# A change to a kernel

A Trainium2 kernel in Tile. Each change is traced through the code before it is run; then its result is given, and at the end why.

## The inputs

From the reference program:

~~~python
D_MODEL = 1024
BATCH = 1
SEQ = 256
DEPTH = 2
DEC_BATCH = 8
DEC_SEQ = 4
PAST_LEN = 2048
PAGE_SIZE = 128
HEAD_DIM = 128
DN_HEADS = 4
DN_DK = HEAD_DIM
DN_DV = HEAD_DIM
DN_QKV = 2 * DN_HEADS * DN_DK + DN_HEADS * DN_DV
CONV_W = 4
RET_HEADS = 4
RET_DK = HEAD_DIM
RET_DV = HEAD_DIM
RET_WIDTH = RET_HEADS * RET_DV
ROPE_BASE = 10000.0
ML_HEADS = 4
ML_DK = HEAD_DIM
ML_DV = HEAD_DIM
ML_WIDTH = ML_HEADS * ML_DV
D_FF = 4 * D_MODEL
CHUNK = 64
DEEPNORM_ALPHA = (2 * DEPTH) ** 0.25
DEEPNORM_BETA = (8 * DEPTH) ** -0.25
LN_EPS = 1e-5
RMS_EPS = 1e-6
PROJ_SIZES = (DN_QKV, DN_HEADS * DN_DV, DN_HEADS, DN_HEADS,
              RET_HEADS * RET_DK, RET_HEADS * RET_DK, RET_WIDTH, RET_WIDTH,
              ML_HEADS * ML_DK, ML_HEADS * ML_DK, ML_WIDTH, ML_WIDTH, ML_HEADS, ML_HEADS,
              3 * D_MODEL)
PROJ_WIDTH = sum(PROJ_SIZES)
kernel_name = 'hybrid_deltanet_retention_mlstm_step'
~~~

The reference program's inputs, by name, type and shape:

~~~text
x_prompt: float32 [1, 256, 1024]
x_sample: float32 [8, 4, 1024]
state_dn_conv: float32 [2, 8, 3, 1536]
state_dn_S: float32 [2, 8, 4, 128, 128]
state_ret_R: float32 [2, 8, 4, 128, 128]
state_ml_C: float32 [2, 8, 4, 128, 128]
state_ml_n: float32 [2, 8, 4, 128]
state_ml_m: float32 [2, 8, 4]
w_in: float32 [2, 1024, 9232]
dn_conv_w: float32 [2, 4, 1536]
dn_A_log: float32 [2, 4]
dn_dt_bias: float32 [2, 4]
dn_norm_w: float32 [2, 128]
ml_i_bias: float32 [2, 4]
ml_f_bias: float32 [2, 4]
ml_norm_w: float32 [2, 512]
w_br_a: float32 [2, 512, 1024]
w_br_b: float32 [2, 512, 1024]
w_br_c: float32 [2, 512, 1024]
w_out: float32 [2, 1024, 1024]
ln1_g: float32 [2, 1024]
ln1_b: float32 [2, 1024]
w_ff1: float32 [2, 1024, 4096]
w_ff2: float32 [2, 4096, 1024]
ln2_g: float32 [2, 1024]
ln2_b: float32 [2, 1024]
~~~

## The kernel

This version passes the check below. Parts that the changes do not touch are left out, as marked.

~~~python
import math
from contextlib import ExitStack
import numpy as np
import concourse.bass as bass
import concourse.tile as tile
from concourse import mybir
from concourse._compat import with_exitstack
F32 = mybir.dt.float32
F32R = mybir.dt.float32r
BF16 = mybir.dt.bfloat16
I32 = mybir.dt.int32
AF = mybir.ActivationFunctionType
ALU = mybir.AluOpType
AX = mybir.AxisListType
PSUM = bass.MemoryType.PSUM
DRAM = bass.MemoryType.DRAM
P = 128
D = 1024
T = 288
TP = 256
NB = 8
NS = 4
H = 4
L = 2
DFF = 4096
ALPHA = (2 * L) ** 0.25
LN_EPS = 1e-5
RMS_EPS = 1e-6
PAST = 2048
BIG = 1e30
SEG = {}
# ... lines 32 to 37 left out
CVW = 315
SB0 = 259
CONST = {}
_W = 0
# ... lines 42 to 46 left out
CONST_W = _W
def host_consts():
    c = np.zeros((P, CONST_W), np.float32)
    def put(n, a):
        o, s = CONST[n]
        c[:, o:o + s] = a
# ... lines 53 to 55 left out
    pos = np.concatenate([np.arange(TP), np.tile(PAST + np.arange(NS), NB)]).astype(np.float32)
    ang = (pos[:, None] * inv[None, :]).astype(np.float32).astype(np.float64)
    cs, sn = np.cos(ang).T, np.sin(ang).T
# ... lines 59 to 73 left out
    same = (hh[:, None] == hh[None, :]) & (bb[:, None] == bb[None, :])
# ... lines 75 to 123 left out
    return c, m.reshape(P, -1), sel, lgam, np.eye(P, dtype=np.float32), np.tile(np.eye(16, dtype=np.float32).reshape(1, 256), (72, 1))
def const_arrays():
    c, m, sel, _, eye, eye16 = host_consts()
    return {"c_f32": c, "c_msk": m, "c_sel": sel, "c_id": eye, "c_eye": eye16}
@with_exitstack
def tile_trunk(ctx, tc, a, dbg=None, nlayers=L):
    nc = tc.nc
    GAM4 = host_consts()[3]
    V, S, G, PE, SP = nc.vector, nc.scalar, nc.gpsimd, nc.tensor, nc.sync
    def pool(name, bufs, **k):
        return ctx.enter_context(tc.tile_pool(name=name, bufs=bufs, **k))
    cp = pool("cp", 1)
    wp = pool("wp", 3)
    xp = pool("xp", 1)
    bp = pool("bp", 16)
    sp = pool("sp", 3)
    rp = pool("rp", 9)
    hp = pool("hp", 5)
    kp = pool("kp", 1)
    pmm = pool("pmm", 3, space=PSUM)
# ... lines 144 to 146 left out
    def nm(s):
        cnt[0] += 1
        return f"{s}_{cnt[0]}"
    def B(name, dt=F32):
        return bp.tile([P, 1260], dt, tag="B", name=nm(name))
    def u9(tl):
        return tl[:, :1152].rearrange("p (u s) -> p u s", s=P)
    def h4(tl):
        return tl[:, :1152].rearrange("p (h t) -> p h t", t=T)
    def HT(name, dt=F32):
        return hp.tile([P, 512], dt, tag="H", name=nm(name))
    def R(name, dt=F32):
        return rp.tile([P, T], dt, tag="R", name=nm(name))
    def PX(name):
        return pmx.tile([P, 512], F32, tag="px", name=nm(name))
    def PM(name):
        return pmm.tile([P, 512], F32, tag="pm", name=nm(name))
    def K(name, *shape, dt=F32, bufs=None):
        kw = {} if bufs is None else {"bufs": bufs}
        return kp.tile([P] + list(shape), dt, tag=name, name=nm(name), **kw)
    def D_(name, ap):
        if dbg is not None:
            dbg(name, ap)
    ident = cp.tile([P, P], F32, name="ident")
# ... lines 171 to 179 left out
    cst = cp.tile([P, CONST_W], F32, name="cst")
    def C(n):
        o, s_ = CONST[n]
        return cst[:, o:o + s_]
    msk = cp.tile([P, 7, P], BF16, name="msk")
    sel = cp.tile([P, 8], F32R, name="sel")
    ones = cp.tile([P, P], F32, name="ones")
    V.memset(ones, 1.0 / 128.0)
    RB = cp.tile([P, T], F32R, name="RB")
    G.memset(RB.bitcast(F32), 0.0)
    vec = cp.tile([P, L, 112], F32, name="vec")
    gbias = cp.tile([P, L, 2], F32, name="gbias")
    G.memset(gbias, 0.0)
    mrow = cp.tile([P, L, NB], F32, name="mrow")
    G.memset(mrow, 0.0)
    VOFF = {}
    def load_consts():
        S.dma_start(cst, a["c_f32"])
        G.dma_start(msk, a["c_msk"].rearrange("p (m s) -> p m s", s=P))
        selr = K("selr", 8)
        S.dma_start(selr, a["c_sel"])
        V.tensor_copy(sel, selr)
    def load_vecs(l):
        st = HT(f"vst{l}")
# ... lines 204 to 218 left out
        ps = PX("vps")
        PE.transpose(ps[:, :r], st[:r, 0:P], ident[:r, :r])
        V.tensor_copy(vec[:, l, :r], ps[:, :r])
    def VEC(l, n_, i):
        return vec[:, l, VOFF[n_] + i:VOFF[n_] + i + 1]
    def split(dst_h, dst_l, src, scale=None):
        if scale is None:
            S.copy(dst_h, src)
            V.tensor_tensor(dst_l, src, dst_h.bitcast(F32), op=ALU.subtract)
        else:
            S.activation(dst_h, src, AF.Copy, scale=scale)
            V.scalar_tensor_tensor(dst_l, src, scale, dst_h.bitcast(F32), op0=ALU.mult, op1=ALU.subtract)
    def stream(W, r0, KT, c0, ncols):
        CW = 2048 // KT
        SW = 1024 // KT
        for c in range(c0, c0 + ncols, CW):
            raw = wp.tile([P, KT, CW], F32, tag="wr", name=nm("wr"))
            SP.dma_start(raw, W[r0:r0 + KT * P, c:c + CW].rearrange("(k p) c -> p k c", p=P))
            for s_ in range(0, CW, SW):
                hi = wp.tile([P, KT, SW], F32R, tag="wh", name=nm("wh"), bufs=2)
                lo = wp.tile([P, KT, SW], F32R, tag="wl", name=nm("wl"), bufs=2)
# ... lines 240 to 243 left out
    def mm3(ps, hi, lo, xh, xl, start=True, stop=True):
        KT = len(xh)
        for k in range(KT):
            PE.matmul(ps, hi[:, k, :], xh[k], start=start and k == 0, stop=False)
            PE.matmul(ps, hi[:, k, :], xl[k], start=False, stop=False)
            PE.matmul(ps, lo[:, k, :], xh[k], start=False, stop=stop and k == KT - 1)
    def rsqrt(out, x, shape):
        f = (lambda n_: R(n_) if shape[0] == T else K(n_, *shape))
        y, t_ = f("rsy"), f("rst")
        V.tensor_scalar(y.bitcast(I32), x.bitcast(I32), 1, None, op0=ALU.logical_shift_right)
        V.tensor_scalar(y.bitcast(I32), y.bitcast(I32), -1, 0x5F1FFFF9, op0=ALU.mult, op1=ALU.add)
        V.tensor_tensor(t_, y, y, op=ALU.mult)
        V.tensor_tensor(t_, t_, x, op=ALU.mult)
        V.tensor_scalar(t_, t_, -0.703952253, 0.703952253 * 2.38924456, op0=ALU.mult, op1=ALU.add)
        V.tensor_tensor(y, y, t_, op=ALU.mult)
        V.tensor_tensor(t_, y, y, op=ALU.mult)
        V.tensor_tensor(t_, t_, x, op=ALU.mult)
        u_ = f("rsu")
        V.tensor_scalar(u_, t_, 0.375, -1.25, op0=ALU.mult, op1=ALU.add)
        V.tensor_tensor(u_, u_, t_, op=ALU.mult)
        V.scalar_tensor_tensor(out, u_, 1.875, y, op0=ALU.add, op1=ALU.mult)
    def bc(col, n):
        return col.unsqueeze(2).to_broadcast([col.shape[0], col.shape[1], n])
    def bcm(m, n):
        return m.unsqueeze(1).to_broadcast([P, n, m.shape[1]])
    GRP = ((0, 4), (4, 8), (8, 9))
    def transpose9(src_p, src_s, evac):
        for g, (u0, u1) in enumerate(GRP):
            ps = PX("tp")
            for u in range(u0, u1):
                src = src_p(u // 4, u % 4) if u < 8 else src_s
                PE.transpose(ps[:, (u - u0) * P:(u - u0 + 1) * P], src, ident)
            evac(u0, u1, ps[:, :(u1 - u0) * P].rearrange("p (u s) -> p u s", s=P))
    def sumsq(dst, src9):
        sq = u9(B("sq"))
        S.activation(sq, src9, AF.Square)
        V.tensor_reduce(dst, sq, axis=AX.X, op=ALU.add)
    XF = xp.tile([P, 8, T], F32, tag="XF", name=nm("XF"))
    XH = xp.tile([P, 8, T], F32R, tag="XH", name=nm("XH"))
    XL = xp.tile([P, 8, T], F32R, tag="XL", name=nm("XL"))
    for f in range(8):
        ps = PX("xps")
# ... lines 286 to 294 left out
    for l in range(nlayers):
# ... lines 296 to 298 left out
        def proj(seg, n, fn):
            for j, hi, lo in stream(w_in, 0, 8, SEG[seg], n):
                ps = PM("pj")
                mm3(ps[:, :T], hi, lo, xh, xl)
                fn(j, ps[:, :T])
# ... lines 304 to 306 left out
        gwh = wp.tile([P, 8, P], F32R, tag="wh", name=nm("gwh"), bufs=2)
        gwl = wp.tile([P, 8, P], F32R, tag="wl", name=nm("gwl"), bufs=2)
# ... lines 309 to 312 left out
        ps = PM("gt")
        mm3(ps[:, :T], gwh, gwl, xh, xl)
        GT = R("GT")
# ... lines 316 to 325 left out
        U = R("U")
        V.tensor_scalar(U, GT, C("sgn"), None, op0=ALU.mult)
        E_ = R("E")
        S.activation(E_, U, AF.Abs)
        S.activation(E_, E_, AF.Exp, scale=-1.0)
        den = R("den")
        V.tensor_scalar(den, E_, 2.0, None, op0=ALU.add)
        V.reciprocal(den, den)
        V.tensor_tensor(E_, E_, den, op=ALU.mult)
        s2 = den
        V.tensor_tensor(s2, E_, E_, op=ALU.mult)
# ... lines 337 to 340 left out
        V.scalar_tensor_tensor(pl, pl, 1.0, E_, op0=ALU.add, op1=ALU.mult)
        V.tensor_scalar(U, U, 0.0, None, op0=ALU.max)
        V.scalar_tensor_tensor(U, pl, 2.0, U, op0=ALU.mult, op1=ALU.add)
        V.tensor_scalar(U, U, sc, None, op0=ALU.mult)
        CS = R("CS")
        V.tensor_tensor_scan(CS, C("rm"), U, 0.0, op0=ALU.mult, op1=ALU.add)
        Fr, gc = CS[32:36], CS[64:68]
        IT = R("IT")
# ... lines 349 to 360 left out
        LB = R("LB")
        def s84(ap):
            return ap[:, TP:T].rearrange("p (b t) -> p b t", t=NS)
# ... lines 364 to 392 left out
        ps = PX("dec")
        PE.matmul(ps[:, :64], ones, dr.rearrange("p i b h -> p (i b h)"), start=True, stop=True)
        DEC = K("DEC", 2, 32)
        V.tensor_scalar(DEC.rearrange("p i x -> p (i x)"), ps[:, :64], 128.0, None, op0=ALU.mult)
        COL = K("COL", 8, 9)
        ps = PX("colp")
# ... lines 399 to 405 left out
        ps = PX("cols")
# ... lines 407 to 413 left out
        EC = K("EC", 6, 9)
        S.activation(EC, COL[:, 2:8, :], AF.Exp)
        beta, acol, gcol = COL[:, 0, :], COL[:, 1, :], COL[:, 2, :]
        egc, emm, egl, ekw, ews = EC[:, 0, :], EC[:, 1, :], EC[:, 3, :], EC[:, 4, :], EC[:, 5, :]
        cd = K("cd", 3, 9)
        ngc, hb, be = cd[:, 0, :], cd[:, 1, :], cd[:, 2, :]
        V.tensor_scalar(ngc, gcol, -1.0, None, op0=ALU.mult)
        V.tensor_scalar(hb, beta, 0.5, None, op0=ALU.mult)
        V.tensor_tensor(be, beta, egc, op=ALU.mult)
        D_(f"COL{l}", COL)
        D_(f"EC{l}", EC)
        conv = {}
        def conv_group(gi, seg):
            CV = B("CV")
# ... lines 428 to 436 left out
            def ev(j, ps):
                S.copy(cv[:, j, 3:SB0], ps[:, :TP])
                S.copy(cvs[:, j, :, 3:7], ps[:, TP:T].rearrange("p (b t) -> p b t", t=NS))
            proj(seg, 512, ev)
            ncv = K("ncv", 4, 27)
# ... lines 442 to 444 left out
            for j in range(4):
                PE.transpose(ps[:27, j * P:(j + 1) * P], ncv[:, j, :], ident)
            nco = HT("nco")
            S.copy(nco[:27, :], ps[:27, :])
            G.dma_start(a["p_dn_conv"][l, 0][:, gi * 512:(gi + 1) * 512], nco[0:3, :])
            G.dma_start(a["s_dn_conv"][l].rearrange("b j c -> (b j) c")[:, gi * 512:(gi + 1) * 512], nco[3:27, :])
            CO = B("CO")
            co = CO[:, :4 * CVW].rearrange("p (h w) -> p h w", w=CVW)
            n = CVW - 3
            V.memset(co[:, :, n:CVW], 0.0)
            for j in range(4):
                S.activation(co[:, j, :n], cv[:, j, 0:n], AF.Copy, scale=VEC(l, "dn_conv_w", gi * 4 + j))
                for w in range(1, 4):
                    V.scalar_tensor_tensor(co[:, j, :n], cv[:, j, w:w + n], VEC(l, "dn_conv_w", 12 * w + gi * 4 + j),
                                           co[:, j, :n], op0=ALU.mult, op1=ALU.add)
            S.activation(CV, CO, AF.Tanh, scale=0.5)
            V.scalar_tensor_tensor(CO, CV, 1.0, CO, op0=ALU.add, op1=ALU.mult)
            cs_ = K(f"cs{gi}", H, NB, NS, bufs=1)
            S.copy(cs_, co[:, :, SB0:SB0 + 56].rearrange("p h (b w) -> p h b w", w=7)[:, :, :, 0:NS])
            conv[seg] = (co, cs_.rearrange("p h b t -> p (h b t)"))
        ssqk = K("ssqk", 2, 9)
        conv_group(1, "dk")
        conv_group(2, "dv")
        conv_group(0, "dq")
        co, cs_ = conv["dk"]
        KR = u9(B("KR"))
        transpose9(lambda c, h: co[:, h, c * P:(c + 1) * P], cs_, lambda u0, u1, ps: S.copy(KR[:, u0:u1], ps))
        sumsq(ssqk[:, 1], KR)
        rqk = K("rqk", 2, 9)
        V.tensor_scalar(ssqk[:, 1], ssqk[:, 1], 4.0 * RMS_EPS, None, op0=ALU.add)
        rsqrt(rqk[:, 1], ssqk[:, 1], [9])
        KH = KR
        V.tensor_tensor(KH, KR, bc(rqk[:, 1], P), op=ALU.mult)
        KT_ = u9(B("KT"))
        transpose9(lambda c, h: KH[:, c * 4 + h], KH[:, 8], lambda u0, u1, ps: S.copy(KT_[:, u0:u1], ps))
        D_(f"KH{l}", KH)
        def rowmask(base, m, c, fresh_mask=True):
            ps = PX("rm")
            if m is not None:
                PE.matmul(ps, msk[:, 0, :], bcm(msk[:, m, :], 4), start=True, stop=False)
            for h in range(H):
                PE.matmul(ps[:, h * P:(h + 1) * P], sel[:, base + h:base + h + 1].to_broadcast([P, P]), RB[:, c * P:(c + 1) * P],
                          start=m is None and h == 0, stop=h == 3)
            return ps.rearrange("p (h t) -> p h t", t=P)
        def rowmask_s(base, m):
            ps = PX("rms")
            PE.matmul(ps[:, :P], msk[:, 0, :], msk[:, m, :], start=True, stop=False)
            for h in range(H):
                PE.matmul(ps[:, 32 * h:32 * h + 32], sel[:, base + h:base + h + 1].to_broadcast([P, P]), RB[:, TP:T], start=False, stop=h == 3)
            return ps[:, :P]
        E2, E1 = u9(B("E2")), u9(B("E1"))
        egl1 = K("egl1", H)
        for c in range(2):
            ps = rowmask(0, 1, c)
            for h in range(H):
                S.activation(E2[:, 4 * c + h], ps[:, h, :], AF.Exp, bias=ngc[:, 4 * c + h:4 * c + h + 1])
            if c == 1:
                S.activation(egl1, ps[:, :, P - 1], AF.Exp)
            ps = rowmask(0, 2, c)
            for h in range(H):
                S.activation(E1[:, 4 * c + h], ps[:, h, :], AF.Exp, bias=gcol[:, 4 * c + h:4 * c + h + 1], scale=-1.0)
        ps = rowmask_s(0, 4)
        S.activation(E2[:, 8], ps, AF.Exp, bias=ngc[:, 8:9])
        ps = rowmask_s(0, 5)
        S.activation(E1[:, 8], ps, AF.Exp, bias=gcol[:, 8:9], scale=-1.0)
        G.tensor_tensor(E1, E1, bc(beta, P), op=ALU.mult)
        MM = E1
        for u0, u1 in GRP:
            ps = PX("G")
            for u in range(u0, u1):
                PE.matmul(ps[:, (u - u0) * P:(u - u0 + 1) * P], KT_[:, u], KT_[:, u], start=True, stop=True)
            V.tensor_tensor(MM[:, u0:u1], E1[:, u0:u1], ps[:, :(u1 - u0) * P].rearrange("p (u s) -> p u s", s=P),
                            op=ALU.mult)
        D_(f"M{l}", MM)
        md = dp.tile([P, 9, P], F32, tag=f"md{l}", name=f"md{l}")
        qd = dp.tile([8, 16, 9, 16], F32, tag=f"qd{l}", name=f"qd{l}")
        SP.dma_start(md, MM)
        MC = R("MC")[:, :256].rearrange("p (i j) -> p i j", j=16)
        XC = R("XC")[:, :256].rearrange("p (i j) -> p i j", j=16)
        SP.dma_start(XC[:72].rearrange("p i j -> p (i j)"), a["c_eye"])
        for b in range(8):
            SP.dma_start(MC[9 * b:9 * b + 9], md[16 * b:16 * b + 16, :, 16 * b:16 * b + 16].rearrange("i u j -> u i j"))
        TC = R("TC")
        for j in range(15):
            n = 15 - j
            tv = TC[:72, :n * (j + 1)].rearrange("p (i j) -> p i j", j=j + 1)
            V.tensor_tensor(tv, MC[:72, j + 1:16, j:j + 1].to_broadcast([72, n, j + 1]),
                            XC[:72, j:j + 1, 0:j + 1].to_broadcast([72, n, j + 1]), op=ALU.mult)
            V.tensor_tensor(XC[:72, j + 1:16, 0:j + 1], XC[:72, j + 1:16, 0:j + 1], tv, op=ALU.subtract)
        for b in range(8):
            SP.dma_start(qd[b].rearrange("i u j -> u i j"), XC[9 * b:9 * b + 9])
        qc = R("qc")[:, :144].rearrange("p (u j) -> p u j", j=16)
        SP.dma_start(qc, qd.rearrange("b i u j -> (b i) u j"))
        QL = u9(B("QL"))
        G.tensor_tensor(QL.rearrange("p u (k j) -> p u k j", j=16), qc.unsqueeze(2).to_broadcast([P, 9, 8, 16]),
                        C("cm16").rearrange("p (k j) -> p k j", j=16).unsqueeze(1).to_broadcast([P, 9, 8, 16]),
                        op=ALU.mult)
        Q16 = u9(B("Q16"))
        V.transpose(Q16, QL)
        E32 = B("E32")[:, :1024].rearrange("p (u s) -> p u s", s=P)
        G.tensor_tensor(E32, MM[:, :8], bcm(C("m32"), 8), op=ALU.mult)
        E128 = MM
        G.tensor_tensor(E128[:, :8], MM[:, :8], bcm(C("m128"), 8), op=ALU.mult)
        def mm4(name, lhs, rhs, u0=0, u1=4):
            ps = PX(name)
            for u in range(u0, u1):
                PE.matmul(ps[:, (u - u0) * P:(u - u0 + 1) * P], lhs(u), rhs(u), start=True, stop=True)
            return ps[:, :(u1 - u0) * P].rearrange("p (u s) -> p u s", s=P)
        Wt = E32
        for c in range(2):
            u0, u1 = 4 * c, 4 * c + 4
            ps = mm4("W", lambda u: E32[:, u], lambda u: Q16[:, u], u0, u1)
            S.copy(Wt[:, u0:u1], ps)
            ps = mm4("Q32", lambda u: QL[:, u], lambda u: Wt[:, u], u0, u1)
            V.tensor_tensor(Q16[:, u0:u1], Q16[:, u0:u1], ps, op=ALU.subtract)
        NT = E32
        for c in range(2):
            u0, u1 = 4 * c, 4 * c + 4
            ps = mm4("NT", lambda u: E128[:, u], lambda u: Q16[:, u], u0, u1)
            S.copy(NT[:, u0:u1], ps)
        co_v, cs_v = conv["dv"]
        R9 = u9(B("R9"))
        transpose9(lambda c, h: co_v[:, h, c * P:(c + 1) * P], cs_v,
                   lambda u0, u1, ps: V.tensor_tensor(R9[:, u0:u1], ps, bc(hb[:, u0:u1], P), op=ALU.mult))
        co_q, cs_q = conv["dq"]
        QS = u9(B("QS"))
        transpose9(lambda c, h: co_q[:, h, c * P:(c + 1) * P], cs_q,
                   lambda u0, u1, ps: S.activation(QS[:, u0:u1], ps, AF.Square))
        V.tensor_reduce(ssqk[:, 0], QS, axis=AX.X, op=ALU.add)
        V.tensor_scalar(ssqk[:, 0], ssqk[:, 0], 4.0 * RMS_EPS, None, op0=ALU.add)
        rsqrt(rqk[:, 0], ssqk[:, 0], [9])
        V.tensor_scalar(rqk[:, 0], rqk[:, 0], float(P) ** -0.5, None, op0=ALU.mult)
        for c in range(2):
            ps = mm4("KQ", lambda u: KT_[:, u], lambda u: co_q[:, u % 4, c * P:(c + 1) * P], 4 * c, 4 * c + 4)
            V.tensor_tensor(E2[:, 4 * c:4 * c + 4], E2[:, 4 * c:4 * c + 4], ps, op=ALU.mult)
        ps = PX("KQs")
        PE.matmul(ps[:, :P], KT_[:, 8], cs_q, start=True, stop=True)
        V.tensor_tensor(E2[:, 8], E2[:, 8], ps[:, :P], op=ALU.mult)
        PT = E2
        KP = KH
        G.tensor_tensor(KP, KH, bc(egl, P), op=ALU.mult)
        OT = u9(B("OT"))
        def solve(c, R0):
            u0, u1 = 4 * c, 4 * c + 4
            ps = mm4("V0", lambda u: Q16[:, u], lambda u: R0[:, u - u0], u0, u1)
            V0 = HT("V0").rearrange("p (u s) -> p u s", s=P)
            S.copy(V0, ps)
            X = V0
            for it in range(3):
                ps = mm4("X", lambda u: NT[:, u], lambda u: X[:, u - u0], u0, u1)
                Xn = HT("X").rearrange("p (u s) -> p u s", s=P)
                V.tensor_tensor(Xn, V0, ps, op=ALU.subtract)
                X = Xn
            return X
        X0 = solve(0, R9[:, 0:4])
        ps = mm4("S1", lambda u: KP[:, u], lambda u: X0[:, u])
        S1 = HT("S1").rearrange("p (u s) -> p u s", s=P)
        S.copy(S1, ps)
        ps = mm4("O0", lambda u: PT[:, u], lambda u: X0[:, u])
        S.copy(OT[:, 0:4], ps)
        ps = mm4("kS", lambda u: KT_[:, 4 + u], lambda u: S1[:, u])
        tmp = HT("tmp").rearrange("p (u s) -> p u s", s=P)
        V.tensor_tensor(tmp, ps, bc(be[:, 4:8], P), op=ALU.mult)
        V.tensor_tensor(R9[:, 4:8], R9[:, 4:8], tmp, op=ALU.subtract)
        ps = mm4("qS", lambda u: co_q[:, u, P:TP], lambda u: S1[:, u])
        qs_ = HT("qs").rearrange("p (u s) -> p u s", s=P)
        V.tensor_tensor(qs_, ps, bc(egc[:, 4:8], P), op=ALU.mult)
        X1 = solve(1, R9[:, 4:8])
        ps = mm4("O1", lambda u: PT[:, 4 + u], lambda u: X1[:, u])
        V.tensor_tensor(OT[:, 4:8], qs_, ps, op=ALU.add)
        ps = mm4("S2", lambda u: KP[:, 4 + u], lambda u: X1[:, u])
        S2 = HT("S2").rearrange("p (u s) -> p u s", s=P)
        for h in range(H):
            V.scalar_tensor_tensor(S2[:, h], S1[:, h], egl1[:, h:h + 1], ps[:, h], op0=ALU.mult, op1=ALU.add)
        G.dma_start(a["p_dn_S"][l, 0].rearrange("h k v -> k h v"), S2)
        def qmask(qs_ap):
            m_ = B("qm")[:, :1024].rearrange("p (h b t) -> p h b t", h=H, b=NB)
            q4 = qs_ap.rearrange("p (h t) -> p h t", h=H)
            for h in range(H):
                G.tensor_tensor(m_[:, h], q4[:, h:h + 1, :].to_broadcast([P, NB, 32]),
                                C("ohr").rearrange("p (b t) -> p b t", b=NB), op=ALU.mult)
            return m_
        def load_state(name, q):
            t_ = sp.tile([P, 8, P], F32, tag="S", name=nm("S"))
            SP.dma_start(t_, a[name][l][2 * q:2 * q + 2].rearrange("b h k v -> k (b h) v"))
            return t_
        def cross(ps, qm, st, q, w=P):
            for i in range(8):
                b, h = 2 * q + i // 4, i % 4
                PE.matmul(ps[32 * h:32 * h + 32, :w], qm[:, h, b, :], st[:, i, :] if w == P else st(b, h),
                          start=b == 0, stop=b == NB - 1, tile_position=(0, 32 * h))
        def vexp(v):
            vh = K("vh", P, dt=F32R)
            vl = K("vl", P, dt=F32R)
            split(vh, vl, v)
            r_ = []
            for x_ in (vh, vl):
                m_ = B("vx", F32R)[:, :1024].rearrange("p (b v) -> p b v", b=NB)
                G.tensor_tensor(m_, x_.bitcast(F32).unsqueeze(1).to_broadcast([P, NB, P]), bc(C("ohc"), P), op=ALU.mult)
                r_.append(m_)
            return r_
        def kexp(k_):
            kh = K("vh", P, dt=F32R)
            kl = K("vl", P, dt=F32R)
            split(kh, kl, k_)
            r_ = []
            for x_ in (kh, kl):
                m_ = HT("kx", F32R).rearrange("p (h k) -> p h k", h=H)
                G.tensor_tensor(m_, x_.bitcast(F32).unsqueeze(1).to_broadcast([P, H, P]), bc(C("ohh"), P), op=ALU.mult)
                r_.append(m_)
            return r_
        def update(st, q, kx, vx, dec, out):
            if not isinstance(dec, list):
                G.tensor_tensor(st, st, bc(dec[:, 8 * q:8 * q + 8], P), op=ALU.mult)
            s4 = st.rearrange("p (b h) v -> p b h v", h=H)
            for hh in range(2):
                ps = PX("up")
                for h in (2 * hh, 2 * hh + 1):
                    o_ = ps[:, (h % 2) * TP:(h % 2) * TP + TP]
                    for i, (k_, v_) in enumerate(((0, 0), (1, 0), (0, 1))):
                        PE.matmul(o_, kx[k_][:, h, :], vx[v_][:, 2 * q:2 * q + 2, :], start=i == 0, stop=i == 2)
                pv = ps.rearrange("p (h b v) -> p b h v", b=2, v=P)
                for h in (2 * hh, 2 * hh + 1):
                    if isinstance(dec, list):
                        V.scalar_tensor_tensor(s4[:, :, h, :], s4[:, :, h, :], dec[h], pv[:, :, h % 2, :],
                                               op0=ALU.mult, op1=ALU.add)
                if not isinstance(dec, list):
                    hs = s4[:, :, 2 * hh:2 * hh + 2, :]
                    V.tensor_tensor(hs, hs, pv, op=ALU.add)
            G.dma_start(out[2 * q:2 * q + 2].rearrange("b h k v -> k (b h) v"), st)
        km = qmask(KT_[:, 8])
        qm = qmask(cs_q)
        psk, psq = PX("kSs"), PX("qSs")
        for q in range(4):
            st = load_state("state_dn_S", q)
            cross(psk, km, st, q)
            cross(psq, qm, st, q)
        ps = psk
        t1 = K("smp", P, bufs=3)
        V.tensor_scalar(t1, ps[:, :P], be[:, 8:9], None, op0=ALU.mult)
        V.tensor_tensor(R9[:, 8], R9[:, 8], t1, op=ALU.subtract)
        t2 = K("smp", P, bufs=3)
        S.activation(t2, psq[:, :P], AF.Copy, scale=egc[:, 8:9])
        ps = PX("Xs")
        PE.matmul(ps[:, :P], Q16[:, 8], R9[:, 8], start=True, stop=True)
        Xs = K("smp", P, bufs=3)
        S.copy(Xs, ps[:, :P])
        ps = PX("Os")
        PE.matmul(ps[:, :P], PT[:, 8], Xs, start=True, stop=True)
        V.tensor_tensor(OT[:, 8], t2, ps[:, :P], op=ALU.add)
        vx, kx = vexp(Xs), kexp(KP[:, 8, :])
        for q in range(4):
            st = load_state("state_dn_S", q)
            update(st, q, kx, vx, DEC[:, 0], a["s_dn_S"][l])
        D_(f"OT{l}", OT)
        OBs = []
        def finish(OT, sig, gate, w):
            ss = K("fss", 9)
            sumsq(ss, OT)
            if sig is not None:
                V.tensor_tensor(ss, ss, sig, op=ALU.mult)
                V.tensor_tensor(ss, ss, sig, op=ALU.mult)
            V.tensor_scalar(ss, ss, 1.0 / P, RMS_EPS, op0=ALU.mult, op1=ALU.add)
            r_ = K("fr", 9)
            rsqrt(r_, ss, [9])
            if sig is not None:
                V.tensor_tensor(r_, r_, sig, op=ALU.mult)
            V.tensor_scalar(r_, r_, 0.5, None, op0=ALU.mult)
            G.tensor_tensor(OT, OT, bc(r_, P), op=ALU.mult)
            OB = gate
            def ev(u0, u1, ps):
                if u0 < 8:
                    t0 = (u0 // 4) * P
                    o_, g_ = OB[:, :, t0:t0 + P], gate[:, :, t0:t0 + P]
                    p_ = ps
                else:
                    o_, g_ = OB[:, :, TP:T], gate[:, :, TP:T]
                    p_ = ps.rearrange("p u (h t) -> p (u h) t", t=32)
                if w is not None:
                    V.scalar_tensor_tensor(o_, p_, w, g_, op0=ALU.mult, op1=ALU.mult)
                else:
                    V.tensor_tensor(o_, p_, g_, op=ALU.mult)
            transpose9(lambda c, h: OT[:, c * 4 + h], OT[:, 8], ev)
            OBs.append(OB)
        def silu_gate(seg):
            ZG = h4(B("ZG"))
            def ev(j, ps):
                S.activation(ZG[:, j, :], ps, AF.Tanh, scale=0.5)
                V.scalar_tensor_tensor(ZG[:, j, :], ZG[:, j, :], 1.0, ps, op0=ALU.add, op1=ALU.mult)
            proj(seg, 512, ev)
            return ZG
        zg = silu_gate("z")
        finish(OT, rqk[:, 0], zg, VEC(l, "dn_norm_w", 0))
        def tproj(seg, scale=None):
            X_ = h4(B(seg))
            def ev(j, ps):
                if scale is None:
                    S.copy(X_[:, j, :], ps)
                else:
                    S.activation(X_[:, j, :], ps, AF.Copy, scale=scale)
            proj(seg, 512, ev)
            return X_
        def sample_of(X_, name):
            s_ = K(name, H, 32, bufs=1)
            V.tensor_copy(s_, X_[:, :, TP:T])
            return s_.rearrange("p h t -> p (h t)")
        def rotary(seg):
            X_ = tproj(seg)
            Y_ = h4(B("rot"))
            SP.dma_start(Y_[0:64], X_[64:128])
            SP.dma_start(Y_[64:128], X_[0:64])
            V.tensor_tensor(X_, X_, bcm(C("cos"), 4), op=ALU.mult)
            G.tensor_tensor(Y_, Y_, bcm(C("sin"), 4), op=ALU.mult)
            V.tensor_tensor(X_, X_, Y_, op=ALU.add)
            return X_
        rq = rotary("rq")
        rqs = sample_of(rq, "cs0")
        rk = rotary("rk")
        rks = sample_of(rk, "cs1")
        RK = u9(B("RK"))
        transpose9(lambda c, h: rk[:, h, c * P:(c + 1) * P], rks,
                   lambda u0, u1, ps: V.tensor_tensor(RK[:, u0:u1], ps, bc(C("kdec")[:, u0:u1], P), op=ALU.mult))
        def blocks3(kt, ks, qt, qs, evac):
            for i, (s_, t_) in enumerate(((0, 0), (1, 1), (0, 1))):
                evac(i, mm4("sc", lambda u: kt[:, u, s_ * P:(s_ + 1) * P], lambda u: qt[:, u, t_ * P:(t_ + 1) * P]))
            ps = PX("scs")
            PE.matmul(ps[:, :P], ks, qs, start=True, stop=True)
            evac(3, ps[:, :P].unsqueeze(1))
        RP = [HT("RP").rearrange("p (u s) -> p u s", s=P) for _ in range(3)] + [K("RPs", 1, P)]
# ... lines 774 to 778 left out
        RV = u9(B("RV"))
        transpose9(lambda c, h: rv[:, h, c * P:(c + 1) * P], rvs, lambda u0, u1, ps: S.copy(RV[:, u0:u1], ps))
        OR = u9(B("OR"))
        ps = mm4("o0", lambda u: RP[0][:, u], lambda u: RV[:, u])
        S.copy(OR[:, 0:4], ps)
        ps = PX("o1")
        for h in range(H):
            PE.matmul(ps[:, h * P:(h + 1) * P], RP[2][:, h], RV[:, h], start=True, stop=False)
            PE.matmul(ps[:, h * P:(h + 1) * P], RP[1][:, h], RV[:, 4 + h], start=False, stop=True)
        S.copy(OR[:, 4:8], ps.rearrange("p (u s) -> p u s", s=P))
        ps = PX("R2")
        for h in range(H):
            for c in range(2):
                PE.matmul(ps[:, h * P:(h + 1) * P], RK[:, 4 * c + h], RV[:, 4 * c + h], start=c == 0, stop=c == 1)
        ro = HT("ro").rearrange("p (u s) -> p u s", s=P)
        S.copy(ro, ps.rearrange("p (u s) -> p u s", s=P))
        G.dma_start(a["p_ret_R"][l, 0].rearrange("h k v -> k h v"), ro)
        qm = qmask(rqs)
        vx, kx = vexp(RV[:, 8]), kexp(RK[:, 8])
        ps = PX("rcr")
        for q in range(4):
            st = load_state("state_ret_R", q)
            cross(ps, qm, st, q)
            update(st, q, kx, vx, GAM4, a["s_ret_R"][l])
        t2 = K("smp", P, bufs=3)
        S.activation(t2, ps[:, :P], AF.Copy, scale=C("qdec"))
        ps = PX("ros")
        PE.matmul(ps[:, :P], RP[3][:, 0], RV[:, 8], start=True, stop=True)
        V.tensor_tensor(OR[:, 8], t2, ps[:, :P], op=ALU.add)
        D_(f"OR{l}", OR)
        gg = silu_gate("rg")
        finish(OR, None, gg, None)
        mq = tproj("mq")
        mqs = sample_of(mq, "cs0")
        mk = tproj("mk", scale=float(P) ** -0.5)
        mks = sample_of(mk, "cs1")
        MK = u9(B("MK"))
        transpose9(lambda c, h: mk[:, h, c * P:(c + 1) * P], mks,
                   lambda u0, u1, ps: V.tensor_tensor(MK[:, u0:u1], ps, bc(ekw[:, u0:u1], P), op=ALU.mult))
        MP = [HT("MP").rearrange("p (u s) -> p u s", s=P) for _ in range(3)] + [K("MPs", 1, P)]
        for i, (s_, t_, m) in enumerate(((0, 0, 3), (1, 1, 3), (0, 1, None))):
            ps = rowmask(4, m, t_)
            for h in range(H):
                S.activation(MP[i][:, h], ps[:, h], AF.Exp, bias=acol[:, 4 * s_ + h:4 * s_ + h + 1], scale=-1.0)
        ps = rowmask_s(4, 6)
        S.activation(MP[3][:, 0], ps, AF.Exp, bias=acol[:, 8:9], scale=-1.0)
        blocks3(mk, mks, mq, mqs, lambda i, ps: V.tensor_tensor(MP[i], MP[i], ps, op=ALU.mult))
        mv = tproj("mv")
        mvs = sample_of(mv, "cs2")
        MV = u9(B("MV"))
        transpose9(lambda c, h: mv[:, h, c * P:(c + 1) * P], mvs, lambda u0, u1, ps: S.copy(MV[:, u0:u1], ps))
        OM = u9(B("OM"))
        dn = K("dn", 9)
        one1 = ones[:, 0:1]
        psd = PX("den")
        ps = mm4("m0", lambda u: MP[0][:, u], lambda u: MV[:, u])
        S.copy(OM[:, 0:4], ps)
        ps = PX("m1")
# ... lines 837 to 845 left out
        ps = PX("C2")
# ... lines 847 to 874 left out
        qm = qmask(mqs)
        vx, kx = vexp(MV[:, 8]), kexp(MK[:, 8])
        ps = PX("mcr")
# ... lines 878 to 881 left out
        t2 = K("smp", P, bufs=3)
        S.activation(t2, ps[:, :P], AF.Copy, scale=ews[:, 8:9])
        psq = PX("qn")
        for q in range(4):
            cross(psq, qm, lambda b, h: n0[:, b * 4 + h:b * 4 + h + 1], q, w=1)
        t3 = K("t3", 1)
        V.tensor_scalar(t3, psq[:, 0:1], ews[:, 8:9], None, op0=ALU.mult)
        ps = PX("mos")
        PE.matmul(ps[:, :P], MP[3][:, 0], MV[:, 8], start=True, stop=True)
        V.tensor_tensor(OM[:, 8], t2, ps[:, :P], op=ALU.add)
        PE.matmul(psd[:, 8:9], MP[3][:, 0], one1, start=True, stop=True)
        V.tensor_scalar(dn, psd[:, 0:9], 128.0, None, op0=ALU.mult)
        V.tensor_tensor(dn[:, 8:9], dn[:, 8:9], t3, op=ALU.add)
        S.activation(dn, dn, AF.Abs)
        V.tensor_tensor(dn, dn, emm, op=ALU.max)
        V.reciprocal(dn, dn)
        D_(f"OM{l}", OM)
        D_(f"dn{l}", dn)
        MG = h4(B("mgate"))
        def ev_mo(j, ps):
            S.activation(MG[:, j, :], ps, AF.Tanh, scale=0.5)
            V.tensor_scalar(MG[:, j, :], MG[:, j, :], 1.0, VEC(l, "ml_norm_w", j), op0=ALU.add, op1=ALU.mult)
        proj("mo", 512, ev_mo)
        finish(OM, dn, MG, None)
        MG_ = [h4(B("mg")) for _ in range(2)]
        for bi, wn in enumerate(("w_br_a", "w_br_b", "w_br_c")):
            OH, OL = h4(B("OH", F32R)), h4(B("OL", F32R))
            split(OH, OL, OBs[bi])
            TG = [h4(B("tg")) for _ in range(2)]
            for j, hi, lo in stream(w_in, 0, 8, SEG["g"] + bi * D, D):
                ps = PM("pg")
                mm3(ps[:, :T], hi, lo, xh, xl)
                S.activation(TG[j // 4][:, j % 4, :], ps[:, :T], AF.Tanh, scale=0.5)
            for j, hi, lo in stream(a[wn][l], 0, 4, 0, D):
                ps = PM("br")
                mm3(ps[:, :T], hi, lo, [OH[:, k, :] for k in range(4)], [OL[:, k, :] for k in range(4)])
                gt = TG[j // 4][:, j % 4, :]
                mg = MG_[j // 4][:, j % 4, :]
                if bi == 0:
                    V.scalar_tensor_tensor(mg, gt, 1.0, ps[:, :T], op0=ALU.add, op1=ALU.mult)
                else:
                    V.scalar_tensor_tensor(gt, gt, 1.0, ps[:, :T], op0=ALU.add, op1=ALU.mult)
                    G.tensor_tensor(mg, mg, gt, op=ALU.add)
        MH = [h4(B("mh", F32R)) for _ in range(2)]
        ML_ = [h4(B("ml", F32R)) for _ in range(2)]
# ... lines 927 to 929 left out
        def layer_norm(tiles, gname, bname, last=False):
# ... lines 931 to 962 left out
            nXF = xp.tile([P, 8, T], F32, tag="XF", name=nm("XF"))
            nXH = None if last else xp.tile([P, 8, T], F32R, tag="XH", name=nm("XH"))
            nXL = None if last else xp.tile([P, 8, T], F32R, tag="XL", name=nm("XL"))
# ... lines 966 to 972 left out
            XF, XH, XL = nXF, nXH, nXL
        def out_tiles():
            mh = [MH[k // 4][:, k % 4, :] for k in range(8)]
            ml = [ML_[k // 4][:, k % 4, :] for k in range(8)]
            for j, hi, lo in stream(a["w_out"][l], 0, 8, 0, D):
                ps = PM("wo")
                mm3(ps[:, :T], hi, lo, mh, ml)
                base = R("ab")
                S.activation(base, XF[:, j, :], AF.Copy, scale=ALPHA)
                yield j, base, YO[j // 4][:, j % 4, :], ps[:, :T]
        YO = [h4(B("yo")) for _ in range(2)]
# ... lines 984 to 987 left out
        AC = [h4(B("ac")) for _ in range(2)]
        def ff_tiles():
            for half in range(2):
                FH = [h4(B("fh", F32R)) for _ in range(4)]
                FL = [h4(B("fl", F32R)) for _ in range(4)]
# ... lines 993 to 1024 left out
_INS = ['x_prompt', 'x_sample', 'state_dn_conv', 'state_dn_S', 'state_ret_R', 'state_ml_C', 'state_ml_n', 'state_ml_m',
        'w_in', 'dn_conv_w', 'dn_A_log', 'dn_dt_bias', 'dn_norm_w', 'ml_i_bias', 'ml_f_bias', 'ml_norm_w',
        'w_br_a', 'w_br_b', 'w_br_c', 'w_out', 'ln1_g', 'ln1_b', 'w_ff1', 'w_ff2', 'ln2_g', 'ln2_b']
_OUTS = [('y_prompt', (1, 256, 1024)), ('y_sample', (8, 4, 1024)),
# ... lines 1029 to 1032 left out
def kernel(**inputs):
# ... lines 1034 to 1039 left out
    for n, v in arrays.items():
        a[n] = nc.dram_tensor(n, v.shape, mybir.dt.from_np(v.dtype), kind="ExternalInput").ap()
    for n, shape in _OUTS:
        a[n] = nc.dram_tensor(n, shape, F32, kind="ExternalOutput").ap()
# ... lines 1044 to 1048 left out
~~~

## The check

Each version is built for the chip and then run in the instruction-level simulator with its race detector on. The run must end, and the outputs must be finite and agree with the reference within bounds. A version can fail by a data race, a semaphore race, a deadlock, NaN or inf, wrong values, a read of memory that it has not written, or a refusal by the build. The simulator fills memory that was never written with NaN and refuses most reads of bytes that still belong to an earlier tile. Tile gives a tile its slot at its first write; tiles of one tag take their slots in the order in which the code first writes them, while other ready work may be reordered; a deadlock over slots is found when the kernel is built.

## Change 1, to the kernel above

~~~diff
--- before.py
+++ after.py
@@ -459,7 +459,7 @@
                                            co[:, j, :n], op0=ALU.mult, op1=ALU.add)
             S.activation(CV, CO, AF.Tanh, scale=0.5)
             V.scalar_tensor_tensor(CO, CV, 1.0, CO, op0=ALU.add, op1=ALU.mult)
-            cs_ = K(f"cs{gi}", H, NB, NS, bufs=1)
+            cs_ = K(f"csd{gi}", H, NB, NS, bufs=1)
             S.copy(cs_, co[:, :, SB0:SB0 + 56].rearrange("p h (b w) -> p h b w", w=7)[:, :, :, 0:NS])
             conv[seg] = (co, cs_.rearrange("p h b t -> p (h b t)"))
         ssqk = K("ssqk", 2, 9)
@@ -478,6 +478,23 @@
         KT_ = u9(B("KT"))
         transpose9(lambda c, h: KH[:, c * 4 + h], KH[:, 8], lambda u0, u1, ps: S.copy(KT_[:, u0:u1], ps))
         D_(f"KH{l}", KH)
+        co_v, cs_v = conv["dv"]
+        R9 = u9(B("R9"))
+        transpose9(lambda c, h: co_v[:, h, c * P:(c + 1) * P], cs_v,
+                   lambda u0, u1, ps: V.tensor_tensor(R9[:, u0:u1], ps, bc(hb[:, u0:u1], P), op=ALU.mult))
+        co_q, cs_q = conv["dq"]
+        QS = u9(B("QS"))
+        transpose9(lambda c, h: co_q[:, h, c * P:(c + 1) * P], cs_q,
+                   lambda u0, u1, ps: S.activation(QS[:, u0:u1], ps, AF.Square))
+        V.tensor_reduce(ssqk[:, 0], QS, axis=AX.X, op=ALU.add)
+        V.tensor_scalar(ssqk[:, 0], ssqk[:, 0], 4.0 * RMS_EPS, None, op0=ALU.add)
+        rsqrt(rqk[:, 0], ssqk[:, 0], [9])
+        V.tensor_scalar(rqk[:, 0], rqk[:, 0], float(P) ** -0.5, None, op0=ALU.mult)
+        def mm4(name, lhs, rhs, u0=0, u1=4):
+            ps = PX(name)
+            for u in range(u0, u1):
+                PE.matmul(ps[:, (u - u0) * P:(u - u0 + 1) * P], lhs(u), rhs(u), start=True, stop=True)
+            return ps[:, :(u1 - u0) * P].rearrange("p (u s) -> p u s", s=P)
         def rowmask(base, m, c, fresh_mask=True):
             ps = PX("rm")
             if m is not None:
@@ -516,6 +533,15 @@
             V.tensor_tensor(MM[:, u0:u1], E1[:, u0:u1], ps[:, :(u1 - u0) * P].rearrange("p (u s) -> p u s", s=P),
                             op=ALU.mult)
         D_(f"M{l}", MM)
+        for c in range(2):
+            ps = mm4("KQ", lambda u: KT_[:, u], lambda u: co_q[:, u % 4, c * P:(c + 1) * P], 4 * c, 4 * c + 4)
+            V.tensor_tensor(E2[:, 4 * c:4 * c + 4], E2[:, 4 * c:4 * c + 4], ps, op=ALU.mult)
+        ps = PX("KQs")
+        PE.matmul(ps[:, :P], KT_[:, 8], cs_q, start=True, stop=True)
+        V.tensor_tensor(E2[:, 8], E2[:, 8], ps[:, :P], op=ALU.mult)
+        PT = E2
+        KP = KH
+        G.tensor_tensor(KP, KH, bc(egl, P), op=ALU.mult)
         md = dp.tile([P, 9, P], F32, tag=f"md{l}", name=f"md{l}")
         qd = dp.tile([8, 16, 9, 16], F32, tag=f"qd{l}", name=f"qd{l}")
         SP.dma_start(md, MM)
@@ -535,88 +561,6 @@
             SP.dma_start(qd[b].rearrange("i u j -> u i j"), XC[9 * b:9 * b + 9])
         qc = R("qc")[:, :144].rearrange("p (u j) -> p u j", j=16)
         SP.dma_start(qc, qd.rearrange("b i u j -> (b i) u j"))
-        QL = u9(B("QL"))
-        G.tensor_tensor(QL.rearrange("p u (k j) -> p u k j", j=16), qc.unsqueeze(2).to_broadcast([P, 9, 8, 16]),
-                        C("cm16").rearrange("p (k j) -> p k j", j=16).unsqueeze(1).to_broadcast([P, 9, 8, 16]),
-                        op=ALU.mult)
-        Q16 = u9(B("Q16"))
-        V.transpose(Q16, QL)
-        E32 = B("E32")[:, :1024].rearrange("p (u s) -> p u s", s=P)
-        G.tensor_tensor(E32, MM[:, :8], bcm(C("m32"), 8), op=ALU.mult)
-        E128 = MM
-        G.tensor_tensor(E128[:, :8], MM[:, :8], bcm(C("m128"), 8), op=ALU.mult)
-        def mm4(name, lhs, rhs, u0=0, u1=4):
-            ps = PX(name)
-            for u in range(u0, u1):
-                PE.matmul(ps[:, (u - u0) * P:(u - u0 + 1) * P], lhs(u), rhs(u), start=True, stop=True)
-            return ps[:, :(u1 - u0) * P].rearrange("p (u s) -> p u s", s=P)
-        Wt = E32
-        for c in range(2):
-            u0, u1 = 4 * c, 4 * c + 4
-            ps = mm4("W", lambda u: E32[:, u], lambda u: Q16[:, u], u0, u1)
-            S.copy(Wt[:, u0:u1], ps)
-            ps = mm4("Q32", lambda u: QL[:, u], lambda u: Wt[:, u], u0, u1)
-            V.tensor_tensor(Q16[:, u0:u1], Q16[:, u0:u1], ps, op=ALU.subtract)
-        NT = E32
-        for c in range(2):
-            u0, u1 = 4 * c, 4 * c + 4
-            ps = mm4("NT", lambda u: E128[:, u], lambda u: Q16[:, u], u0, u1)
-            S.copy(NT[:, u0:u1], ps)
-        co_v, cs_v = conv["dv"]
-        R9 = u9(B("R9"))
-        transpose9(lambda c, h: co_v[:, h, c * P:(c + 1) * P], cs_v,
-                   lambda u0, u1, ps: V.tensor_tensor(R9[:, u0:u1], ps, bc(hb[:, u0:u1], P), op=ALU.mult))
-        co_q, cs_q = conv["dq"]
-        QS = u9(B("QS"))
-        transpose9(lambda c, h: co_q[:, h, c * P:(c + 1) * P], cs_q,
-                   lambda u0, u1, ps: S.activation(QS[:, u0:u1], ps, AF.Square))
-        V.tensor_reduce(ssqk[:, 0], QS, axis=AX.X, op=ALU.add)
-        V.tensor_scalar(ssqk[:, 0], ssqk[:, 0], 4.0 * RMS_EPS, None, op0=ALU.add)
-        rsqrt(rqk[:, 0], ssqk[:, 0], [9])
-        V.tensor_scalar(rqk[:, 0], rqk[:, 0], float(P) ** -0.5, None, op0=ALU.mult)
-        for c in range(2):
-            ps = mm4("KQ", lambda u: KT_[:, u], lambda u: co_q[:, u % 4, c * P:(c + 1) * P], 4 * c, 4 * c + 4)
-            V.tensor_tensor(E2[:, 4 * c:4 * c + 4], E2[:, 4 * c:4 * c + 4], ps, op=ALU.mult)
-        ps = PX("KQs")
-        PE.matmul(ps[:, :P], KT_[:, 8], cs_q, start=True, stop=True)
-        V.tensor_tensor(E2[:, 8], E2[:, 8], ps[:, :P], op=ALU.mult)
-        PT = E2
-        KP = KH
-        G.tensor_tensor(KP, KH, bc(egl, P), op=ALU.mult)
-        OT = u9(B("OT"))
-        def solve(c, R0):
-            u0, u1 = 4 * c, 4 * c + 4
-            ps = mm4("V0", lambda u: Q16[:, u], lambda u: R0[:, u - u0], u0, u1)
-            V0 = HT("V0").rearrange("p (u s) -> p u s", s=P)
-            S.copy(V0, ps)
-            X = V0
-            for it in range(3):
-                ps = mm4("X", lambda u: NT[:, u], lambda u: X[:, u - u0], u0, u1)
-                Xn = HT("X").rearrange("p (u s) -> p u s", s=P)
-                V.tensor_tensor(Xn, V0, ps, op=ALU.subtract)
-                X = Xn
-            return X
-        X0 = solve(0, R9[:, 0:4])
-        ps = mm4("S1", lambda u: KP[:, u], lambda u: X0[:, u])
-        S1 = HT("S1").rearrange("p (u s) -> p u s", s=P)
-        S.copy(S1, ps)
-        ps = mm4("O0", lambda u: PT[:, u], lambda u: X0[:, u])
-        S.copy(OT[:, 0:4], ps)
-        ps = mm4("kS", lambda u: KT_[:, 4 + u], lambda u: S1[:, u])
-        tmp = HT("tmp").rearrange("p (u s) -> p u s", s=P)
-        V.tensor_tensor(tmp, ps, bc(be[:, 4:8], P), op=ALU.mult)
-        V.tensor_tensor(R9[:, 4:8], R9[:, 4:8], tmp, op=ALU.subtract)
-        ps = mm4("qS", lambda u: co_q[:, u, P:TP], lambda u: S1[:, u])
-        qs_ = HT("qs").rearrange("p (u s) -> p u s", s=P)
-        V.tensor_tensor(qs_, ps, bc(egc[:, 4:8], P), op=ALU.mult)
-        X1 = solve(1, R9[:, 4:8])
-        ps = mm4("O1", lambda u: PT[:, 4 + u], lambda u: X1[:, u])
-        V.tensor_tensor(OT[:, 4:8], qs_, ps, op=ALU.add)
-        ps = mm4("S2", lambda u: KP[:, 4 + u], lambda u: X1[:, u])
-        S2 = HT("S2").rearrange("p (u s) -> p u s", s=P)
-        for h in range(H):
-            V.scalar_tensor_tensor(S2[:, h], S1[:, h], egl1[:, h:h + 1], ps[:, h], op0=ALU.mult, op1=ALU.add)
-        G.dma_start(a["p_dn_S"][l, 0].rearrange("h k v -> k h v"), S2)
         def qmask(qs_ap):
             m_ = B("qm")[:, :1024].rearrange("p (h b t) -> p h b t", h=H, b=NB)
             q4 = qs_ap.rearrange("p (h t) -> p h t", h=H)
@@ -672,33 +616,8 @@
                     hs = s4[:, :, 2 * hh:2 * hh + 2, :]
                     V.tensor_tensor(hs, hs, pv, op=ALU.add)
             G.dma_start(out[2 * q:2 * q + 2].rearrange("b h k v -> k (b h) v"), st)
-        km = qmask(KT_[:, 8])
-        qm = qmask(cs_q)
-        psk, psq = PX("kSs"), PX("qSs")
-        for q in range(4):
-            st = load_state("state_dn_S", q)
-            cross(psk, km, st, q)
-            cross(psq, qm, st, q)
-        ps = psk
-        t1 = K("smp", P, bufs=3)
-        V.tensor_scalar(t1, ps[:, :P], be[:, 8:9], None, op0=ALU.mult)
-        V.tensor_tensor(R9[:, 8], R9[:, 8], t1, op=ALU.subtract)
-        t2 = K("smp", P, bufs=3)
-        S.activation(t2, psq[:, :P], AF.Copy, scale=egc[:, 8:9])
-        ps = PX("Xs")
-        PE.matmul(ps[:, :P], Q16[:, 8], R9[:, 8], start=True, stop=True)
-        Xs = K("smp", P, bufs=3)
-        S.copy(Xs, ps[:, :P])
-        ps = PX("Os")
-        PE.matmul(ps[:, :P], PT[:, 8], Xs, start=True, stop=True)
-        V.tensor_tensor(OT[:, 8], t2, ps[:, :P], op=ALU.add)
-        vx, kx = vexp(Xs), kexp(KP[:, 8, :])
-        for q in range(4):
-            st = load_state("state_dn_S", q)
-            update(st, q, kx, vx, DEC[:, 0], a["s_dn_S"][l])
-        D_(f"OT{l}", OT)
-        OBs = []
-        def finish(OT, sig, gate, w):
+        OBs = [None] * 3
+        def finish(OT, sig, gate, w, bi):
             ss = K("fss", 9)
             sumsq(ss, OT)
             if sig is not None:
@@ -725,7 +644,7 @@
                 else:
                     V.tensor_tensor(o_, p_, g_, op=ALU.mult)
             transpose9(lambda c, h: OT[:, c * 4 + h], OT[:, 8], ev)
-            OBs.append(OB)
+            OBs[bi] = OB
         def silu_gate(seg):
             ZG = h4(B("ZG"))
             def ev(j, ps):
@@ -733,8 +652,6 @@
                 V.scalar_tensor_tensor(ZG[:, j, :], ZG[:, j, :], 1.0, ps, op0=ALU.add, op1=ALU.mult)
             proj(seg, 512, ev)
             return ZG
-        zg = silu_gate("z")
-        finish(OT, rqk[:, 0], zg, VEC(l, "dn_norm_w", 0))
         def tproj(seg, scale=None):
             X_ = h4(B(seg))
             def ev(j, ps):
@@ -807,7 +724,64 @@
         V.tensor_tensor(OR[:, 8], t2, ps[:, :P], op=ALU.add)
         D_(f"OR{l}", OR)
         gg = silu_gate("rg")
-        finish(OR, None, gg, None)
+        finish(OR, None, gg, None, 1)
+        QL = u9(B("QL"))
+        G.tensor_tensor(QL.rearrange("p u (k j) -> p u k j", j=16), qc.unsqueeze(2).to_broadcast([P, 9, 8, 16]),
+                        C("cm16").rearrange("p (k j) -> p k j", j=16).unsqueeze(1).to_broadcast([P, 9, 8, 16]),
+                        op=ALU.mult)
+        Q16 = u9(B("Q16"))
+        V.transpose(Q16, QL)
+        E32 = B("E32")[:, :1024].rearrange("p (u s) -> p u s", s=P)
+        G.tensor_tensor(E32, MM[:, :8], bcm(C("m32"), 8), op=ALU.mult)
+        E128 = MM
+        G.tensor_tensor(E128[:, :8], MM[:, :8], bcm(C("m128"), 8), op=ALU.mult)
+        Wt = E32
+        for c in range(2):
+            u0, u1 = 4 * c, 4 * c + 4
+            ps = mm4("W", lambda u: E32[:, u], lambda u: Q16[:, u], u0, u1)
+            S.copy(Wt[:, u0:u1], ps)
+            ps = mm4("Q32", lambda u: QL[:, u], lambda u: Wt[:, u], u0, u1)
+            V.tensor_tensor(Q16[:, u0:u1], Q16[:, u0:u1], ps, op=ALU.subtract)
+        NT = E32
+        for c in range(2):
+            u0, u1 = 4 * c, 4 * c + 4
+            ps = mm4("NT", lambda u: E128[:, u], lambda u: Q16[:, u], u0, u1)
+            S.copy(NT[:, u0:u1], ps)
+        def solve(c, R0):
+            u0, u1 = 4 * c, 4 * c + 4
+            ps = mm4("V0", lambda u: Q16[:, u], lambda u: R0[:, u - u0], u0, u1)
+            V0 = HT("V0").rearrange("p (u s) -> p u s", s=P)
+            S.copy(V0, ps)
+            X = V0
+            for it in range(3):
+                ps = mm4("X", lambda u: NT[:, u], lambda u: X[:, u - u0], u0, u1)
+                Xn = HT("X").rearrange("p (u s) -> p u s", s=P)
+                V.tensor_tensor(Xn, V0, ps, op=ALU.subtract)
+                X = Xn
+            return X
+        OT = u9(B("OT"))
+        X0 = solve(0, R9[:, 0:4])
+        ps = mm4("S1", lambda u: KP[:, u], lambda u: X0[:, u])
+        S1 = HT("S1").rearrange("p (u s) -> p u s", s=P)
+        S.copy(S1, ps)
+        ps = mm4("O0", lambda u: PT[:, u], lambda u: X0[:, u])
+        S.copy(OT[:, 0:4], ps)
+        ps = mm4("kS", lambda u: KT_[:, 4 + u], lambda u: S1[:, u])
+        tmp = HT("tmp").rearrange("p (u s) -> p u s", s=P)
+        V.tensor_tensor(tmp, ps, bc(be[:, 4:8], P), op=ALU.mult)
+        V.tensor_tensor(R9[:, 4:8], R9[:, 4:8], tmp, op=ALU.subtract)
+        ps = mm4("qS", lambda u: co_q[:, u, P:TP], lambda u: S1[:, u])
+        qs_ = HT("qs").rearrange("p (u s) -> p u s", s=P)
+        V.tensor_tensor(qs_, ps, bc(egc[:, 4:8], P), op=ALU.mult)
+        X1 = solve(1, R9[:, 4:8])
+        ps = mm4("O1", lambda u: PT[:, 4 + u], lambda u: X1[:, u])
+        V.tensor_tensor(OT[:, 4:8], qs_, ps, op=ALU.add)
+        ps = mm4("S2", lambda u: KP[:, 4 + u], lambda u: X1[:, u])
+        S2 = HT("S2").rearrange("p (u s) -> p u s", s=P)
+        for h in range(H):
+            V.scalar_tensor_tensor(S2[:, h], S1[:, h], egl1[:, h:h + 1], ps[:, h], op0=ALU.mult, op1=ALU.add)
+        G.dma_start(a["p_dn_S"][l, 0].rearrange("h k v -> k h v"), S2)
+        zg = silu_gate("z")
         mq = tproj("mq")
         mqs = sample_of(mq, "cs0")
         mk = tproj("mk", scale=float(P) ** -0.5)
@@ -902,7 +876,33 @@
             S.activation(MG[:, j, :], ps, AF.Tanh, scale=0.5)
             V.tensor_scalar(MG[:, j, :], MG[:, j, :], 1.0, VEC(l, "ml_norm_w", j), op0=ALU.add, op1=ALU.mult)
         proj("mo", 512, ev_mo)
-        finish(OM, dn, MG, None)
+        finish(OM, dn, MG, None, 2)
+        km = qmask(KT_[:, 8])
+        qm = qmask(cs_q)
+        psk, psq = PX("kSs"), PX("qSs")
+        for q in range(4):
+            st = load_state("state_dn_S", q)
+            cross(psk, km, st, q)
+            cross(psq, qm, st, q)
+        ps = psk
+        t1 = K("smp", P, bufs=3)
+        V.tensor_scalar(t1, ps[:, :P], be[:, 8:9], None, op0=ALU.mult)
+        V.tensor_tensor(R9[:, 8], R9[:, 8], t1, op=ALU.subtract)
+        t2 = K("smp", P, bufs=3)
+        S.activation(t2, psq[:, :P], AF.Copy, scale=egc[:, 8:9])
+        ps = PX("Xs")
+        PE.matmul(ps[:, :P], Q16[:, 8], R9[:, 8], start=True, stop=True)
+        Xs = K("smp", P, bufs=3)
+        S.copy(Xs, ps[:, :P])
+        ps = PX("Os")
+        PE.matmul(ps[:, :P], PT[:, 8], Xs, start=True, stop=True)
+        V.tensor_tensor(OT[:, 8], t2, ps[:, :P], op=ALU.add)
+        vx, kx = vexp(Xs), kexp(KP[:, 8, :])
+        for q in range(4):
+            st = load_state("state_dn_S", q)
+            update(st, q, kx, vx, DEC[:, 0], a["s_dn_S"][l])
+        D_(f"OT{l}", OT)
+        finish(OT, rqk[:, 0], zg, VEC(l, "dn_norm_w", 0), 0)
         MG_ = [h4(B("mg")) for _ in range(2)]
         for bi, wn in enumerate(("w_br_a", "w_br_b", "w_br_c")):
             OH, OL = h4(B("OH", F32R)), h4(B("OL", F32R))
~~~

### Trace

1. The hunks, in order.
 - a: `conv_group` tag `cs{gi}` becomes `csd{gi}` (kp, [128,4,8,4] F32, 512 B each).
 - b: `R9`, `QS`, the `rqk[:, 0]` chain and `mm4` move up, before `rowmask`.
 - c: the `KQ`/`KQs` products into `E2`, and `KP = KH*egl`, move to just after `MM`.
 - d: `QL`, `Q16`, `E32`, `NT`, `OT`, `solve` and `S2` leave their place.
 - e: the sample block (`km` to `D_(OT)`) leaves; `OBs = [None] * 3`; `finish` gains `bi`.
 - f: `OBs[bi] = OB`.
 - g: `silu_gate("z")` and its `finish` leave.
 - h: `finish(OR, ..., 1)`, then block d is placed, then `zg`.
 - i: `finish(OM, ..., 2)`, then the sample block, then `finish(OT, ..., 0)`.

2. Sample tags. Does a long-lived `cs_q` block `sample_of(rq, "cs0")`? `cs_q` is now read by `qm = qmask(cs_q)` after the mLSTM part. `sample_of` writes tags cs0, cs1 and probably cs2 with bufs=1. Under the old tag, `rqs` would wait for a later reader. The renamed tags csd0, csd1 and csd2 have one tile each per layer, so `cs_ = K(f"csd{gi}", ...)` keeps them apart. The next layer's csd0 waits only for this layer's `qmask`, which is earlier in code.

3. Tag B, 16 slots, first writes in code order. At the first rowmask the live set is KR (as KH/KP), KT_, co_q and R9. CO of dk ends at its transpose, CO of dv at the `R9` transposes, and QS at `tensor_reduce`. Adding E2 and E1 gives 6.

4. Retention, on top of 6: rq 7, its rot 8 (released), rk 8, rot 9 (released), RK 9. rq and rk end at `blocks3`. With RK, RV and OR the count is 9, qm 10, two vx 12. After `update` it falls to 7 with OR; gg 8, sq 9; after `finish` OR is gone, leaving 7. Lines 774 to 778 are left out; the names rv and rvs come from there.

5. Block d: QL 8, Q16 9, E32 10. QL ends at the second "Q32"; MM (as E128) ends at the last "NT", leaving 8; OT 9. After the "qS" matmul co_q ends, and after solve(1) NT ends. Left: KR, KT_, R9, E2, gg, Q16, OT = 7. zg makes 8.

6. mLSTM: mq 9, mk 10, MK 11. After `blocks3` mq and mk go, leaving 9; mv 10, MV 11, OM 12. mv goes, 11; qm 12, vx 14. That is the peak on printed lines, two below 16. Lines 837 to 845, 847 to 874 and 878 to 881 are left out and may hold tiles; nothing is assumed about them. Then MK and MV go: 9 with OM, MG 10, sq 11, leaving 9. The sample block: km 10, qm 11, vx 12 and 13 at most. `finish(OT)` adds one. Then only zg, gg and MG remain, as the branch loop expects. No slot wait points forward in code.

7. Tag R, 9 slots. `qc` is now held from its DMA until the G write of `QL`. Between them, does any code take R? `rsqrt` with shape [9] takes `K`, because `shape[0] == T` is false. Retention and `silu_gate` take B, H, K and PM, among others, but no R. Hence qc waits on nothing and blocks nothing in the printed lines.

8. Tag H, 5 slots. Solve(1) holds S1, qs_, V0, X and Xn = 5, with X0 and tmp already read. Are RP, ro or kx still held? Their last readers ("o1", the `p_ret_R` DMA, `update`) are earlier in code. MP is allocated after `S2`'s DMA. In the sample block kx holds 2; MP's last printed reader, the `psd[:, 8:9]` matmul, reads `MP[3]`, a K tile.

9. Small K tiles. `rqk` is one tile per layer: column 1 is written first, column 0 by the moved rsqrt, and the late `finish` reads column 0. rsy, rst and rsu are consumed inside each call, so later calls wait only backwards. `cd` (be, hb), `EC`, `DEC` and `egl1` have printed single allocations per layer and remain live longer. smp with bufs=3: t1, t2, Xs come after the mLSTM t2, whose reader is the OM add. vh and vl: each use ends in the G products of `vexp` or `kexp`, before the next.

10. In-place writes. Does `KP = KH` destroy something needed? KH is read by the KT_ transposes, before the multiply; later only KP is read. Does `E2` gain KQ too early? The exps write E2[:, 0:9], and the KQ hunk follows them. MM is sent by `SP.dma_start(md, MM)`, then read for E32, and overwritten through E128 later; the WAR edge is one Tile tracks. R9[:, 4:8] is altered before solve(1), R9[:, 8] only in the sample block; disjoint units, same arithmetic.

11. Names at first use: `mm4` is defined before "KQ" and before `blocks3`. `solve` follows Q16 and NT. `qmask`, `load_state`, `cross`, `vexp`, `kexp` and `update` remain defined before retention. Lambdas over `c` run inside the same trip. All three printed `finish` calls carry five arguments, and indices 1, 2, 0 fill the list before `split(OH, OL, OBs[bi])`; index 0 meets w_br_a, with OB = zg, so the pairing is kept.

12. PSUM. Lines 144 to 146 hide the px count. `psk` and `psq` are open together, as before, with no other PX inside their q loop. `psd` is last read by the `dn` line before the new position, so it adds nothing there. `cross` uses `start=b == 0` per column group of 32 partitions; the Trainium skill's PSUM page says `first_mm` clears the bank only on the quadrants written, so the four heads in one bank do not clear one another. The two accumulators are in two banks.

13. Engine legality. The moved G operations read SBUF only, among them `QL` from qc and cst, KP from KH and EC, E32 and E128 from MM and cst. PSUM readers are V and S. Moving needs no new operand form.

14. Space. The growth is three tags of 512 B, 1,536 B per partition. cp has left-out parts, so the total cannot be formed; the growth is small.

15. DRAM. md and qd are still written and read in the same place, and qc is filled before retention. `s_dn_S` and `p_dn_S` have single writers per region. The SP queue holds only loads that wait for slots released by earlier code.

16. Forecast: no fault follows from the printed lines. The riskiest new access is `qmask(cs_q)` after the mLSTM part, closed by `K(f"csd{gi}", ...)`; next is the B count, at 14 of 16 by step 6. The remaining doubt is in left-out lines of the mLSTM part. The version should pass.

Verdict before the run: it passes the check (chance of passing: 89 in 100).

### Result

The version passed the check.

## Why change 1 passed

A near version deadlocked:

~~~text
DeadlockException: Deadlock detected!
Tile S_249_1698 (needed by I-1699, InstDMACopy from kernel.py::573) is waiting for a slot of tag 'S' of pool 'sp' (bufs=3); all of that tag's slots are held by S_240_1611, S_243_1640, S_246_1669.
Tile nsin_1382_9576 (needed by I-9577, InstDMACopy from kernel.py::834) is waiting for a slot of tag 'nsin' of pool 'kp' (bufs=1); all of that tag's slots are held by nsin_406_2700.
Tile cs0_175_1241 (needed by I-1242, InstTensorCopy from kernel.py::666) is waiting for a slot of tag 'cs0' of pool 'kp' (bufs=1); all of that tag's slots are held by cs0_115_862.
[cut]
~~~

From that version to this one:

~~~diff
--- before.py
+++ after.py
@@ -460,5 +460,5 @@
             S.activation(CV, CO, AF.Tanh, scale=0.5)
             V.scalar_tensor_tensor(CO, CV, 1.0, CO, op0=ALU.add, op1=ALU.mult)
-            cs_ = K(f"cs{gi}", H, NB, NS, bufs=1)
+            cs_ = K(f"csd{gi}", H, NB, NS, bufs=1)
             S.copy(cs_, co[:, :, SB0:SB0 + 56].rearrange("p h (b w) -> p h b w", w=7)[:, :, :, 0:NS])
             conv[seg] = (co, cs_.rearrange("p h b t -> p (h b t)"))
~~~

The fragile place is the long life of `cs_q`. It is written in `conv_group(0, "dq")`, but its last reader, `qm = qmask(cs_q)`, now follows the mLSTM `finish`. Before that reader, `rqs = sample_of(rq, "cs0")` and `mqs = sample_of(mq, "cs0")` each make a tile of tag cs0 with `bufs=1`.

The near version kept `K(f"cs{gi}", ...)`, so `cs_q` held the only cs0 slot. Its message names the pair: `cs0_175_1241`, needed by an InstTensorCopy, waits while `cs0_115_862` holds the slot. That fits `V.tensor_copy(s_, X_[:, :, TP:T])` in `sample_of`, likely for `rqs`.

`rqs` waits for the late `qmask(cs_q)`. That call writes a new tag B tile, whose first write may not pass the earlier B tiles of retention, among them `qmask(rqs)`, which needs `rqs`. The stated slot rules decide this: a slot at first write, and first writes of a tag in code order. The S wait is likely a consequence, since retention's `cross` needs that mask; the nsin wait is likely one too, but its line is left out.

`K(f"csd{gi}", ...)` takes `cs_q` out of cs0, and the deadlock goes. The `cs_` tile of dk and `cs_v` end at early transposes, so only gi = 0 collided. The tag B order still holds: every printed wait points to earlier readers, with a printed peak of 14 of 16.

On a chip. No chip run of this version is shown, and a pass in the simulator leaves that open.

The trace in hindsight. The forecast was right. Step 2 decided it: `rqs` "would wait for a later reader" under the old tag, which is the pair in the near version's message.

Step 15 is false in "The SP queue holds only loads": SP also issues the writes `SP.dma_start(md, MM)` and those to `qd[b]`, and the SBUF copies in `rotary`. These too wait on earlier code, so the outcome stands.

The recounts of tag B (12, 10 and 14 at the three peaks), of tag H (5 of 5 in solve(1)) and of the 1,536 B growth hold. Steps 4, 6, 12 and 14 leaned on left-out lines: the middle of retention, the mLSTM middle, the px count and the cp total. The pass settles that the build finds slots and space for this order.

To carry over. When a block that reads an old tile is moved past code that makes tiles of the same tag, check that tag's bufs against the tiles now live together, names built by an f-string such as `cs{gi}` included, and follow whether the moved reader can run before the blocked writer.
